# A change to a kernel

A Trainium2 kernel in raw Bass. Each change is traced through the code before it is run; then its result is given, and at the end why.

## The inputs

From the reference program:

~~~python
D_MODEL = 2048
BATCH = 1
SEQ = 256
DEPTH = 2
N_A_LAYERS = DEPTH // 2
N_B_LAYERS = DEPTH - N_A_LAYERS
EPS = 1e-6
MOD_INIT = 0.1
N_MOD = 6
CHUNK = 128
SGU_WIDTH = 2 * D_MODEL
SGU_GROUPS = 16
SGU_GROUP_DIM = SGU_WIDTH // SGU_GROUPS
D_FF = 11 * D_MODEL // 4
CONV_W = 3
N_HEADS = 16
HEAD_DIM = D_MODEL // N_HEADS
N_KV = 4
GROUP = N_HEADS // N_KV
N_BRANCH = 3
N_KV_TENSORS = 2 * N_BRANCH
CMP_LEN = 32
CMP_STRIDE = 16
SLC_LEN = 64
SLC_TOPK = 16
N_FORCED_LOCAL = 2
WINDOW = 512
Q_BLOCK = 128
NEG_INF = -1e30
FORCE_BONUS = 1e4
kernel_name = 'yoco_sgu_nsa_hybrid'
~~~

The reference program's inputs, by name, type and shape:

~~~text
x: float32 [1, 256, 2048]
c: float32 [1, 2048]
mod_w: float32 [2, 2048, 12288]
mod_b: float32 [2, 12288]
norm_gain: float32 [2, 2, 2048]
ffn_w_up: float32 [2, 2048, 11264]
ffn_conv_w: float32 [2, 3, 11264]
ffn_conv_b: float32 [2, 11264]
ffn_w_down: float32 [2, 5632, 2048]
sgu_w_in: float32 [1, 2048, 8192]
sgu_v_gain: float32 [1, 4096]
sgu_w_s: float32 [1, 16, 128, 128]
sgu_b_s: float32 [1, 16, 128]
sgu_w_out: float32 [1, 4096, 2048]
kv_gain: float32 [2048]
kv_mod_w: float32 [2048, 4096]
kv_mod_b: float32 [4096]
w_kv: float32 [2048, 3072]
cmp_pos: float32 [2, 32, 128]
cmp_w1: float32 [2, 4096, 128]
cmp_w2: float32 [2, 128, 128]
k_gain: float32 [3, 128]
nsa_w_in: float32 [1, 2048, 2096]
nsa_q_gain: float32 [1, 128]
nsa_w_o: float32 [1, 2048, 2048]
~~~

## The kernel

This version passes the check below. Parts that the changes do not touch are left out, as marked.

~~~python
from contextlib import ExitStack
import numpy as np
import concourse.bass as bass
from concourse import mybir
P = 128
D = 2048
T = 256
KT = D // P
EPS = 1e-6
SGU_W = 2 * D
SGU_G = 16
D_FF = 11 * D // 4
FT = D_FF // P
NH, NKV, HD = 16, 4, 128
GRP = NH // NKV
CMP_LEN, CMP_STRIDE = 32, 16
NCMP = T // CMP_STRIDE - 1
NB = NKV * NCMP
NGATE = 3 * NH
BIG = 1e30
COLS = 512
TPC = COLS // P
KPP = 4
PIECE = KPP * COLS
SUB = PIECE // 2
# ... lines 26 to 46 left out
PAT = {
    "P0": "sssEsEsEsssE",
    "P2": "sssEsEsEsmssEm",
    "P3": "sssEsEsEsmmssEm",
    "D0": "sssEsEsEsEss",
    "D3": "sssEsEsEsmmEssm",
    "F2": "sssEsEsEsEssmm",
# ... lines 54 to 64 stand in the diff
    return QUARTERS * READY_QUARTER + sum(2 if j in GAIN_OF else 1 for j in range(2, k + 1))
def mod_place(m):
    if m < 2 * KT:
        quarter, r = divmod(m, 2 * KT // QUARTERS)
        return r // TPC, TPC * quarter + r % TPC
    return divmod(m, KT)
class Chunk:
    def __init__(self, kind, loc, pattern, source):
        self.kind, self.loc, self.pattern, self.source = kind, loc, pattern, source
        self.tokens = PAT[pattern]
# ... lines 75 to 88 stand in the diff
    for layer in range(2):
        if layer == 1:
            phases.append(("kv", [Chunk(k, j, p, ("kv", j)) for k, j, p in (
                ("kvf", 0, "F3"), ("kvf", 1, "P3"), ("kvf", 2, "P3"), ("kvt", 3, "P3"), ("kvf", 4, "P3"),
                ("kvt", 5, "P3"))]))
            phases.append(("q", [Chunk("q", 0, "F3", ("q", 0))]))
            phases.append(("cmp", [Chunk("cmp", 0, "P0", ("cmp", 0))]))
            phases.append(("q1", [Chunk("q", 1 + i, "P3", ("q", 0)) for i in range(3)]))
            phases.append(("gate", [Chunk("gate", 0, "G1", ("gate", 0))]))
            add("wo", ["dn"], 4, "P3", ("wo", 0))
        for part, (ups, up_pat, dn_pat) in enumerate(
                ((4, "P2", "P3"), (4, "P2", "P3"), (3, "P2", "Q1")) if layer == 0 else
# ... lines 101 to 107 stand in the diff
    count = dict(c=0, G=0, S=0, M=0, zlo=0, zsum=0, tap2=0, tap1=0, conv=0, gated=0, prod=0, ahi=0, alo=0, xup=0,
                 vread=0, moved=0)
    every, mod_end = [], []
    for name, chunks in phases:
        for ch in chunks:
            ch.in_looped = is_looped(name, chunks)
            ch.n = dict(count)
            ch.piece_of, ch.kinds_of = [], []
            halves = 0
            for tok in ch.tokens:
                if tok == "m" or (tok == "s" and halves % 2 == 0):
                    ch.kinds_of.append("m" if tok == "m" else "w")
                halves += tok == "s"
                if tok != "E":
                    ch.piece_of.append(len(ch.kinds_of) - 1)
# ... lines 123 to 134 left out
            count["c"] += 1
            if k in ("ua", "uv", "u", "kvf", "q", "cmp", "gate"):
                count["zlo"] += 1
                count["zsum"] += 1
            if k in ("ua", "uv"):
                count["tap2"] += 1
                count["tap1"] += 1
                count["conv"] += 1
            if k in ("ua", "u"):
                count["gated"] += 1
            if k in ("uv", "u"):
                count["prod"] += 1
                count["ahi"] += 1
                count["alo"] += 1
            if k == "dn":
# ... lines 150 to 163 stand in the diff
        return "xlow", TPC * (ch.n["xup"] + 1)
    return "zsum", ch.n["zsum"] + 1
class At:
    def __init__(self, first, second=None, it=None, back=0):
        self.first, self.second, self.it, self.back = first, second, it, back
    def val(self, f):
# ... lines 170 to 177 left out
def walk(eng, phases, step):
    prev = None
    for name, chunks in phases:
# ... lines 181 to 183 left out
        for i, ch in enumerate(straight):
# ... lines 185 to 193 left out
PHASES, EVERY, TOTAL, MOD_END = plan()
BY_NAME = dict(PHASES)
ORDER = {ch.n["c"]: ch for ch in EVERY}
def build(nc, io, stop=None):
    phases = PHASES
    if stop is not None:
        names = [n for n, _ in PHASES]
        phases = PHASES[:names.index(stop)]
# ... lines 202 to 204 left out
    with ctx:
# ... lines 206 to 223 left out
        temp = sb("temp", [P, 2, TPC * T])
# ... lines 225 to 231 left out
        vstat = sb("vstat", [P, 24])
        pick = sb("pick", [P, 2 * NH - 1])
        eps = sb("eps", [P, 1])
        banks = ctx.enter_context(nc.psum_tensor("banks", [P, 8, 512], F32))
# ... lines 236 to 251 left out
        def sem(name):
            return ctx.enter_context(nc.semaphore(name))
        raw_loaded = [sem(f"raw_loaded{s}") for s in range(RAW_SLOTS)]
        hi_ready = sem("hi_ready")
        stream = sem("stream")
        sub_done = sem("sub_done")
# ... lines 258 to 284 left out
        h_ready = sem("h_ready")
# ... lines 286 to 289 left out
        conv = sem("conv")
        gated = sem("gated")
        prod = sem("prod")
        ahi = sem("ahi")
        alo = sem("alo")
# ... lines 295 to 300 stand in the diff
        vrstd = sem("vrstd")
        vrec = sem("vrec")
        masked = sem("masked")
        wsn = sem("wsn")
        mixed = sem("mixed")
# ... lines 306 to 341 left out
        read_sems = {"vread": vread, "zsum": zsum, "xlow": xlow}
# ... lines 343 to 346 left out
        H_OF = {"head": (SH1_0, SC1_0, True), "up00": (SH2_0, SC2_0, True), "kv": (SH_KV, SC_KV, True),
                "q": (SH1_1, SC1_1, False), "up10": (SH2_1, SC2_1, True)}
        H_ORDER = [n for n, _ in PHASES if n in H_OF]
        STAT_ORDER = [n for n in H_ORDER if H_OF[n][2]]
        FINISHED = {"sgu_o0": [G1_0], "sgu_o1": [SH2_0], "up00": [SC2_0], "dn00": [G2_0],
                    "up01": [SH_KV], "up02": [SC_KV], "kv": [SH1_1, SC1_1], "wo": [G1_1, SH2_1], "up10": [SC2_1],
# ... lines 353 to 355 left out
        PHASE_OF = {}
        for pname, chunks in PHASES:
            for ch in chunks:
                PHASE_OF[id(ch)] = pname
        X_FROM = {"up00": "sgu_o1", "kv": "dn02", "up10": "wo"}
        def h_index(name):
# ... lines 362 to 367 stand in the diff
            else:
                which, value = free_rule(cur.first)
                step = free_rule(cur.second)[1] - value
                value = value - step * (1 + cur.back) + cur.it * step
            eng.wait_ge(read_sems[which], value)
        def stages_at(name, cur, first, e):
            if cur.first.kind == "vh":
# ... lines 375 to 378 left out
        def done_wait(eng, prev):
            eng.wait_ge(sub_done, prev.val(lambda c: c.n["S"] + c.nsub))
# ... lines 381 to 406 left out
        def attention_act(act):
# ... lines 408 to 412 left out
            act.activation(sq_c, kcmp[:, :], ACT.Square).then_inc(cmp_keys_squared, 1)
# ... lines 414 to 419 left out
            act.wait_ge(zsum, BY_NAME["gate"][0].n["zsum"] + 1)
            act.activation(gates_t, gates_t, ACT.Sigmoid).then_inc(gates_ready, 1)
            for i in range(len(UNITS) + 4):
# ... lines 423 to 434 left out
                if 1 <= i <= len(UNITS):
# ... lines 436 to 438 left out
                    for b, (o, n) in enumerate(((0, NCMP), (16, keys), (16 + T, keys))):
                        part = scores(j)[:, o:o + n]
                        last = act.activation(part, part, ACT.Exp, bias=neg_max[:, 3 * j + b:3 * j + b + 1],
                                              accum_out=denom[:, 3 * j + b:3 * j + b + 1])
                    last.then_inc(exp_ready, 1)
# ... lines 444 to 456 left out
        def attention_dve(dve):
# ... lines 458 to 475 left out
            for b, k in ((1, k_slc), (2, k_win)):
                last = dve.scalar_tensor_tensor(
# ... lines 478 to 480 left out
            last.then_inc(keys_normed, 1)
# ... lines 482 to 490 left out
            for i in range(len(UNITS) + 4):
                if i < len(UNITS):
# ... lines 493 to 500 left out
                    dve.scalar_tensor_tensor(out=short, in0=dist[:, 0:NCMP], scalar=-slopes[h], in1=short,
                                             op0=ALU.mult, op1=ALU.add).then_inc(scores_biased, 1)
# ... lines 503 to 534 left out
        def attention_pool(pool):
            for j in range(len(UNITS)):
                keys = P * (UNITS[j][1] + 1)
                pool.wait_ge(coef_ready, j + 1)
                for b, (o, n) in enumerate(((0, NCMP), (16, keys), (16 + T, keys))):
                    part = scores(j)[:, o:o + n]
                    last = pool.tensor_scalar(part, part, coef[:, 3 * j + b:3 * j + b + 1], None, ALU.mult)
                last.then_inc(weights_scaled, 1)
        def attention_pe(pe):
# ... lines 544 to 547 left out
            for g in range(NKV):
                last = pe.matmul(banks[0:NCMP, 6, HD * g:HD * (g + 1)],
                                 cmp_g[:, NB + NCMP * g:NB + NCMP * (g + 1)], small[:, C_W2 + HD:C_W2 + 2 * HD],
                                 start=True, stop=True, skip_group_check=True)
            last.then_inc(cmp_done, 1)
            pe.wait_ge(keys_squared, 1)
            for r in range(2 * NKV):
                last = pe.matmul(banks[0:16, 7, 0:T], pick[:, NH - 1 - r:2 * NH - 1 - r],
                                 squares[:, 4096 + T * r:4096 + T * (r + 1)], start=(r == 0),
                                 stop=(r == 2 * NKV - 1))
            last.then_inc(square_sums, 1)
            pe.wait_ge(cmp_keys_squared, 1)
            pe.matmul(banks[:, 5, 0:NB], ones[:, :], sq_c, start=True, stop=True).then_inc(square_sums, 1)
            pe.wait_ge(zsum, BY_NAME["q1"][-1].n["zsum"] + 1)
            for h in range(NH):
                if h % TPC == 0:
                    pe.wait_ge(queries_squared, h // TPC + 1)
                last = pe.matmul(banks[0:16, 1, 0:T], pick[:, NH - 1 - h:2 * NH - 1 - h],
                                 squares[:, T * h:T * (h + 1)], start=(h == 0), stop=(h == NH - 1))
            last.then_inc(square_sums, 1)
            pe.wait_ge(rms_inverted, 2)
            pe.wait_ge(zsum, BY_NAME["gate"][0].n["zsum"] + 1)
            for r in range(2 * NKV):
                last = pe.matmul(banks[:, 4 + r // 2, T * (r % 2):T * (r % 2 + 1)],
                                 ident[0:16, r:r + 1].to_broadcast([16, P]), r_k, start=True, stop=True,
                                 skip_group_check=True)
            last.then_inc(key_rms_spread, 1)
            pe.wait_ge(rms_inverted, 3)
            for qb in range(2):
                last = pe.transpose(banks[:, 2, 16 * qb:16 * (qb + 1)], r_q[:, P * qb:P * (qb + 1)],
                                    ident[0:16, 0:16])
            last.then_inc(query_rms_turned, 1)
            pe.wait_ge(gates_ready, 1)
            pe.wait_ge(keys_normed, 2)
            for qb in range(2):
                last = pe.transpose(banks[:, 7, NGATE * qb:NGATE * (qb + 1)], gates_t[:, P * qb:P * (qb + 1)],
                                    ident[0:NGATE, 0:NGATE])
            last.then_inc(gates_turned, 1)
# ... lines 586 to 632 left out
        def z_view(prev):
            kind = prev.first.kind
            if kind in ("ua", "uv"):
# ... lines 636 to 638 left out
            if kind == "q":
                o = TPC * T * prev.first.loc
                return q_raw[:, o:o + TPC * T].rearrange("p (j t) -> p j t", j=TPC)
            dst = {0: kc0, 1: vc0, 2: k_slc, 4: k_win}[prev.first.loc]
            return dst.rearrange("p (j t) -> p j t", j=4)
        def local(prev):
            phase = BY_NAME[PHASE_OF[id(prev.first)]]
            c0 = 0 if prev.first.kind == "v" else phase[0].n["c"]
            per = 2 if prev.first.kind in ("ua", "uv") else 1
            return prev.val(lambda c: (c.n["c"] - c0) // per)
        def act_tiles(prev):
# ... lines 650 to 655 stand in the diff
            name = PHASE_OF[id(prev.first)]
            layer, part = int(name[2]), int(name[3])
            k = local(prev)
            base = (C_CONVB + layer * 2 * FT) if tap is None else C_CONVW + (layer * 3 + tap) * 2 * FT
            base += (FT if prev.first.kind == "uv" else 0) + 16 * part + j
            return small[:, base + 4 * k:base + 4 * k + 1] if isinstance(k, int) else \
# ... lines 662 to 665 left out
        def mix_weights(dve):
            dve.wait_ge(vsq, 16)
            dve.tensor_reduce(vstat[:, 16:18], vstat[:, 0:16].rearrange("p (n c) -> p n c", n=2), AX.X, ALU.add) \
                .then_inc(vred, 1)
            dve.wait_ge(vred, 1)
            dve.tensor_scalar(vstat[:, 20:22], vstat[:, 16:18], 1.0 / SGU_W, EPS, ALU.mult, ALU.add) \
# ... lines 672 to 674 left out
            dve.reciprocal(vstat[:, 22:24], vstat[:, 18:20]).then_inc(vrec, 1)
            dve.wait_ge(vrec, 1)
            dve.wait_ge(masked, 1)
            for n in range(2):
                dve.tensor_scalar(w_sn[:, n, :, :], w_sT, vstat[:, 22 + n:23 + n], None, ALU.mult).then_inc(wsn, 1)
        def mix_tiles(dve, g):
            dve.wait_ge(mix_loaded, 32)
            for ct in range(SGU_W // P):
                dve.wait_ge(mixed, ct + 1)
                dve.scalar_tensor_tensor(
# ... lines 685 to 687 left out
                    op0=ALU.mult, op1=ALU.add).then_inc(sv_ready, 1)
        block = ctx.enter_context(nc.Block())
        @block.sync
        def _(sp):
            def first_pieces(slots):
                for s in slots:
                    sp.dma_start(raw[:, s, :], io["stream"][s * P:(s + 1) * P, :]).then_inc(raw_loaded[s], 16)
# ... lines 695 to 700 left out
            with sp.Fori(1, full) as i:
                for s in range(RAW_SLOTS):
                    sp.wait_ge(stream, i * (2 * RAW_SLOTS) + (2 * (s + 1) - 2 * RAW_SLOTS))
                    sp.dma_start(raw[:, s, :], io["stream"][bass.ds(i * (RAW_SLOTS * P) + s * P, P), :]) \
                        .then_inc(raw_loaded[s], 16)
            for g in range(full * RAW_SLOTS, n_pieces):
                sp.wait_ge(stream, 2 * (g - RAW_SLOTS + 1))
                sp.dma_start(raw[:, g % RAW_SLOTS, :], io["stream"][g * P:(g + 1) * P, :]) \
                    .then_inc(raw_loaded[g % RAW_SLOTS], 16)
            last = phases[-1][1]
# ... lines 711 to 717 left out
        def _(act):
# ... lines 719 to 722 left out
            for q in range(QUARTERS):
                if q >= 2:
                    act.wait_ge(x_squares_read, q - 1)
                act.activation(temp[:, q % 2, :], x[:, TPC * q:TPC * (q + 1), :].rearrange("p k t -> p (k t)"),
                               ACT.Square).then_inc(x_squared, 1)
# ... lines 728 to 731 left out
            def split_hi(cur, u, tok):
                off, chunk = cur.first.piece_of[tok], cur.first
                slot = cur.static(lambda c: (c.n["G"] + off) % RAW_SLOTS)
                out = cur.static(lambda c: (c.n["S"] + u) % SPLIT_SLOTS)
                act.wait_ge(raw_loaded[slot], cur.val(lambda c: 16 * ((c.n["G"] + off) // RAW_SLOTS + 1)))
                if cur.second is not None or chunk.n["S"] + u >= SPLIT_SLOTS:
                    act.wait_ge(sub_done, cur.val(lambda c: c.n["S"] + u - SPLIT_SLOTS + 1))
# ... lines 739 to 744 stand in the diff
                    k = STAT_ORDER.index(name)
                    act.wait_ge(xhalf, 3 * k)
                    for j in range(TPC):
                        act.wait_ge(xlow, TPC * BY_NAME[X_FROM[name]][3].n["xup"] + j + 1)
                        act.activation(y4[:, j, :], x[:, 3 * TPC + j, :], ACT.Square).then_inc(squared, 1)
                    act.wait_ge(summed, k + 1)
# ... lines 751 to 755 left out
                for kt in tiles:
                    act.wait_ge(normed, KT * i + kt + 1)
                    act.activation(h_op[:, kt, 0:T], temp8[:, kt % 8, :], ACT.Identity, bias=vec(shift, kt)) \
                        .then_inc(h_hi, 1)
            def evacuate(e, name, cur, prev, first):
                kind = prev.first.kind
                g = group(prev)
                if e == 0 and kind in ("ua", "uv", "u", "kvf", "q", "cmp", "gate"):
                    done_wait(act, prev)
# ... lines 765 to 777 left out
                    act.activation(out, src, ACT.Copy).then_inc(zlo, 1)
# ... lines 779 to 789 left out
                if e == 1 and kind == "u":
                    act.wait_ge(zsum, prev.val(lambda c: c.n["zsum"] + 1))
                    act.activation(gt, y, ACT.Gelu_apprx_tanh).then_inc(gated, 1)
                if e == 3 and kind in ("uv", "u"):
                    act.wait_ge(prod, prev.val(lambda c: c.n["prod"] + 1))
                    act.activation(act_tiles(prev)[:, :, 0:T], y4, ACT.Copy).then_inc(ahi, 1)
                if e == 1 and kind == "cmp":
                    act.wait_ge(zsum, prev.val(lambda c: c.n["zsum"] + 1))
                    act.activation(cmp_g[:, :], cmp_g[:, :], ACT.Gelu_apprx_tanh).then_inc(cmp_gelu, 1)
                if e == 2 and kind == "cmp":
                    act.activation(squares[:, 4096:6144], scratch[:, 4096:6144], ACT.Square).then_inc(keys_squared, 1)
                done_q = 0 if kind == "cmp" else prev.first.loc if kind == "q" and prev.first.loc else None
                if e == 2 and done_q is not None:
                    act.wait_ge(zsum, prev.first.n["zsum"] + 1)
# ... lines 804 to 827 stand in the diff
                    act.activation(dst.rearrange("p (n c) -> p n c", n=2), banks[:, g:g + 2, :], ACT.Copy) \
                        .then_inc(vread, 1)
                if e == 3 and name == "kv" and not first and cur.first.loc in (3, 4):
                    i = cur.first.loc - 3
                    act.wait_ge(blk, i + 1)
                    act.activation(blk_view(i)[:, :, 0:NB], blocks.rearrange("p (l n) -> p l n", l=CMP_LEN),
                                   ACT.Copy).then_inc(blk_hi, 1)
                if e == 3 and first and name == "sgu_u0":
                    act.wait_ge(vmean, 1)
                    act.activation(vstat[:, 18:20], vstat[:, 20:22], ACT.Sqrt).then_inc(vrstd, 1)
                if e == 3 and first and name == "wo":
# ... lines 839 to 850 stand in the diff
                            quarter = cur.first.loc
                            make_h(name, range(TPC * quarter, TPC * (quarter + 1)), first,
                                   READY_QUARTER * (quarter + 1))
                        for stage in stages_at(name, cur, first, e):
                            evacuate(stage, name, cur, prev, first)
                        if first and name in H_OF and name != "head":
                            make_h(name, h_tiles(e), H_OF[name][2] and e == 0, ready_after(H_OF[name][1]))
                        e += 1
            walk(act, phases, step)
        @block.vector
        def _(dve):
# ... lines 862 to 867 left out
            def split_lo(cur, u, tok):
# ... lines 869 to 873 left out
                half = (u % 2) * SUB
                dve.tensor_tensor(w_lo[:, out, 0:n], raw[:, slot, half:half + n], w_hi[:, out, 0:n].bitcast(F32),
                                  ALU.subtract).then_inc(stream, 2 if chunk.kind == "gate" else 1)
            def mod_piece(cur, m, tok):
                off = cur.first.piece_of[tok]
                slot = cur.static(lambda c: (c.n["G"] + off) % RAW_SLOTS)
                dve.wait_ge(raw_loaded[slot], cur.val(lambda c: 16 * ((c.n["G"] + off) // RAW_SLOTS + 1)))
                looped = cur.first.in_looped
                slice_, kt = mod_place(cur.first.n["M"] + m)
                column = KT * slice_ + kt
# ... lines 884 to 887 left out
                dve.tensor_tensor_reduce(raw[:, slot, :], raw[:, slot, :], c_all[:, :], 1.0, 0.0, ALU.mult, ALU.add,
                                         out).then_inc(stream, 2)
                of_chunk = cur.first.kinds_of.count("m")
                if m == of_chunk - 1:
                    if looped:
                        dve.wait_ge(stream, cur.val(lambda c: 2 * (c.n["G"] + off + 1)))
                        first_column = cur.val(lambda c: c.n["M"])
# ... lines 895 to 900 stand in the diff
                    if MOD_END[k]["moved"]:
# ... lines 902 to 908 stand in the diff
                    .then_inc(mod_ready, 1)
                if k in GAIN_OF:
                    g = C_GAIN + KT * GAIN_OF[k] + lo
                    dve.wait_ge(mod_ready, ready - 1)
                    dve.scalar_tensor_tensor(out=out, in0=out, scalar=1.0, in1=small[:, g:g + n], op0=ALU.add,
# ... lines 914 to 917 left out
            def make_h(name, tiles, fresh, ready):
                i = h_index(name)
                shift, scale, _ = H_OF[name]
# ... lines 921 to 928 left out
                def norm(kt):
                    if kt >= 8:
                        dve.wait_ge(h_ready, KT * i + kt - 7)
                    elif i:
                        dve.wait_ge(h_ready, KT * i)
                    dve.scalar_tensor_tensor(out=temp8[:, kt % 8, :], in0=x[:, kt, :], scalar=vec(scale, kt),
                                             in1=rstd[:, :], op0=ALU.mult, op1=ALU.mult).then_inc(normed, 1)
                def low(kt):
                    dve.wait_ge(h_hi, KT * i + kt + 1)
                    dve.scalar_tensor_tensor(out=h_op[:, kt, T:HILO], in0=temp8[:, kt % 8, :],
                                             scalar=vec(shift, kt), in1=h_op[:, kt, 0:T].bitcast(F32),
                                             op0=ALU.add, op1=ALU.subtract).then_inc(h_ready, 1)
# ... lines 941 to 946 left out
            def evacuate(e, name, cur, prev, first):
# ... lines 948 to 951 left out
                if e == 0 and kind in ("ua", "uv", "u", "kvf", "q", "cmp", "gate"):
# ... lines 953 to 959 left out
                    dve.tensor_tensor(out, src, out, ALU.add).then_inc(zsum, 1)
                if e == 1 and kind in ("ua", "uv"):
                    dve.wait_ge(zeroed, 1)
                    for j in range(TPC):
                        dve.wait_ge(tap2, prev.val(lambda c: TPC * c.n["tap2"]) + j + 1)
                        dve.scalar_tensor_tensor(
                            out=y4[:, j, :], in0=zpad[:, j, 1:1 + T], scalar=conv_col(prev, 1, j),
                            in1=y4[:, j, :], op0=ALU.mult, op1=ALU.add).then_inc(tap1, 1)
                    for j in range(TPC):
                        dve.wait_ge(tap1, prev.val(lambda c: TPC * c.n["tap1"]) + j + 1)
                        last = dve.scalar_tensor_tensor(
                            out=y4[:, j, :], in0=zpad[:, j, 0:T], scalar=conv_col(prev, 0, j),
                            in1=y4[:, j, :], op0=ALU.mult, op1=ALU.add)
                    last.then_inc(conv, 1)
                whole = first and name in H_OF
                if kind == "dn" and (e == 0 or e == 1 and not whole):
# ... lines 976 to 980 left out
                    for part, j in UPDATES["all" if whole else e]:
# ... lines 982 to 985 left out
                        else:
                            done_wait(dve, prev)
                        kt = TPC * prev.first.loc + j
                        dve.scalar_tensor_tensor(
                            out=x[:, kt, :], in0=banks[:, g + j, T * part:T * (part + 1)], scalar=vec(gate, kt),
                            in1=x[:, kt, :], op0=ALU.mult, op1=ALU.add).then_inc(xlow if part else xup, 1)
                if kind == "uv" and first and e == 2:
# ... lines 993 to 995 left out
                if kind == "uv" and first and e == 3:
# ... lines 997 to 1000 left out
                if e == 3 and first and name == "sgu_u0":
                    mix_weights(dve)
                if e == 3 and first and name == "wo":
                    attention_dve(dve)
            def step(name, cur, prev, first):
                u = m = e = 0
# ... lines 1007 to 1012 stand in the diff
                        m += 1
                        if name == "head" and first and m == 6:
                            invert_rms(0)
                    else:
                        if first and e == 0:
                            for k in FINISHED.get(name, []):
                                mod_vector(k)
                        if name == "head":
                            if first:
                                dve.wait_ge(small_loaded, 16)
                            for k in (SH1_0, SC1_0):
                                mod_vector(k, cur.first.loc)
                            quarter = cur.first.loc
                            make_h(name, range(TPC * quarter, TPC * (quarter + 1)), first,
                                   READY_QUARTER * (quarter + 1))
# ... lines 1028 to 1038 left out
        def _(pool):
# ... lines 1040 to 1043 left out
            def sum_squares(k, q):
# ... lines 1045 to 1048 left out
                pool.wait_ge(xlow, TPC * (BY_NAME[X_FROM[name]][q].n["xup"] + 1))
# ... lines 1050 to 1056 left out
                pool.tensor_tensor(gt[:, 512:1024], y[:, 0:512], y[:, 512:1024], ALU.add).then_inc(xhalf, 1)
                pool.wait_ge(xhalf, n + 1)
                pool.tensor_tensor(gt[:, 256:512], gt[:, 512:768], gt[:, 768:1024], ALU.add).then_inc(xquarter, 1)
# ... lines 1060 to 1062 left out
                else:
                    pool.tensor_tensor(gt[:, 0:256], gt[:, 0:256], gt[:, 256:512], ALU.add).then_inc(xsum, 1)
# ... lines 1065 to 1067 left out
            def step(name, cur, prev, first):
                kind = prev.first.kind if prev else None
                if kind == "u" or kind == "uv" and not first:
# ... lines 1071 to 1074 left out
                    else:
                        half = int(PHASE_OF[id(prev.first)][-1])
# ... lines 1077 to 1088 left out
                if name == "kv" and not first and cur.first.loc in (3, 4):
                    i = cur.first.loc - 3
                    src = (kc0, vc0)[i]
                    pool.wait_ge(zsum, BY_NAME["kv"][i].n["zsum"] + 1)
                    if i:
                        pool.wait_ge(blk_lo, 1)
                    else:
                        pool.wait_ge(h_ready, KT * (h_index("kv") + 1))
                    for g in range(NKV):
                        token = src[:, g * T:(g + 1) * T].rearrange("p (n l) -> p l n", l=CMP_STRIDE)
                        for part in range(2):
                            c0 = C_POS + CMP_LEN * i + CMP_STRIDE * part
                            last = pool.tensor_tensor(
# ... lines 1102 to 1106 left out
                    last.then_inc(blk, 1)
# ... lines 1108 to 1114 left out
        def _(pe):
            def operand_wait(name, u):
# ... lines 1117 to 1120 left out
                if name in H_OF and name != "head":
                    pe.wait_ge(h_ready, KT * h_index(name) + 2 * (u + 1))
# ... lines 1123 to 1128 left out
                elif name.startswith("sgu_o"):
                    pe.wait_ge(alo, BY_NAME["sgu_u" + name[-1]][need - 1].n["alo"] + 1)
# ... lines 1131 to 1136 left out
            for q in range(QUARTERS):
                pe.wait_ge(x_squared, q + 1)
                for j in range(TPC):
                    last = pe.matmul(banks[:, 0, 0:T], ones[:, :], temp[:, q % 2, T * j:T * (j + 1)],
                                     start=(q == 0 and j == 0), stop=(q == QUARTERS - 1 and j == TPC - 1))
                last.then_inc(summed if q == QUARTERS - 1 else x_squares_read, 1)
            def step(name, cur, prev, first):
# ... lines 1144 to 1150 left out
                if first and name in H_OF and H_OF[name][2] and name != "head":
# ... lines 1152 to 1154 left out
                    for j in range(TPC):
                        pe.wait_ge(squared, TPC * (k - 1) + j + 1)
                        last = pe.matmul(banks[:, 0, 0:T], ones[:, :], y[:, T * j:T * (j + 1)], start=False,
                                         stop=(j == TPC - 1))
                    last.then_inc(summed, 1)
                operand = h_op if name in ("head", "sgu_v", "sgu_u0", "sgu_u1", "kv", "q", "q1", "gate") or \
                    name.startswith("up") else act_op
                u = 0
                for tok, t in enumerate(cur.first.tokens):
                    if t != "s":
                        continue
                    off = cur.first.piece_of[tok]
                    slot = cur.static(lambda c: (c.n["S"] + u) % SPLIT_SLOTS)
                    pe.wait_ge(stream, cur.val(lambda c: 2 * (c.n["G"] + off) + u % 2 + 1))
                    if first:
# ... lines 1170 to 1177 stand in the diff
                            for k in range(2):
# ... lines 1179 to 1188 stand in the diff
                        lo = w_lo[:, slot, 0:KT * NGATE].rearrange("p (k c) -> p k c", k=KT)
                        for kt in range(KT):
                            pe.matmul(banks[0:NGATE, g, :], hi[:, kt, :], operand[:, kt, :], start=(kt == 0),
                                      stop=False, skip_group_check=True)
                            last = pe.matmul(banks[0:NGATE, g, 0:T], lo[:, kt, :], operand[:, kt, 0:T],
                                             start=False, stop=(kt == KT - 1), skip_group_check=True)
                    elif kind == "cmp":
                        hi = w_hi[:, slot, :].rearrange("p (l c) -> p l c", l=8)
                        lo = w_lo[:, slot, :].rearrange("p (l c) -> p l c", l=8)
                        i = u // 4
                        for k in range(8):
                            row = 8 * (u % 4) + k
                            rows = blk_view(i)[:, row, :]
                            pe.matmul(banks[:, g + i, 0:2 * NB], hi[:, k, :], rows, start=(row == 0), stop=False,
                                      skip_group_check=True)
                            last = pe.matmul(banks[:, g + i, 0:NB], lo[:, k, :], rows[:, 0:NB], start=False,
                                             stop=(row == CMP_LEN - 1), skip_group_check=True)
                    else:
                        hi = w_hi[:, slot, :].rearrange("p (k c) -> p k c", k=2)
                        lo = w_lo[:, slot, :].rearrange("p (k c) -> p k c", k=2)
                        last_kt = 2 * cur.first.nsub - 1
                        for j in range(TPC):
                            for k in range(2):
                                kt = 2 * u + k
                                pe.matmul(banks[:, g + j, :], hi[:, k, P * j:P * (j + 1)], operand[:, kt, :],
                                          start=(kt == 0), stop=False, skip_group_check=True)
                                last = pe.matmul(banks[:, g + j, 0:T], lo[:, k, P * j:P * (j + 1)],
                                                 operand[:, kt, 0:T], start=False, stop=(kt == last_kt),
                                                 skip_group_check=True)
                            if kind == "dn" and u == cur.first.nsub - 1 and j < TPC - 1:
                                last.then_inc(tile_done, 1)
                    last.then_inc(sub_done, 1)
                    u += 1
            def mix_pe(g):
                pe.wait_ge(vread, 8)
                for ct in range(SGU_W // P):
                    if ct >= 4:
                        pe.wait_ge(sv_ready, ct - 3)
                    for n in range(2):
                        if ct == 0:
                            pe.wait_ge(wsn, n + 1)
                        last = pe.matmul(banks[:, g + ct % 4, P * n:P * (n + 1)], sv[:, ct, P * n:P * (n + 1)],
                                         w_sn[:, n, ct // 2, :], start=True, stop=True, skip_group_check=True)
                    last.then_inc(mixed, 1)
                pe.wait_ge(sv_ready, SGU_W // P)
            walk(pe, phases, step)
def stream_pieces(a):
# ... lines 1236 to 1242 left out
    def weights(ch):
        s, i = ch.source, ch.loc
        if s not in cache:
# ... lines 1246 to 1260 left out
            elif s[0] == "kv":
# ... lines 1262 to 1265 left out
                cache[s] = cut(a["nsa_w_o"][0])
            elif s[0] == "cmp":
                cache[s] = a["cmp_w1"].reshape(2, 2, 16, P, HD).transpose(0, 1, 3, 2, 4).reshape(1, 4, P, PIECE)
            elif s[0] == "gate":
                g = a["nsa_w_in"][0][:, D:].reshape(KT, P, NGATE).transpose(1, 0, 2).reshape(P, KT * NGATE)
                cache[s] = np.zeros((1, 1, P, PIECE), np.float32)
# ... lines 1272 to 1278 stand in the diff
            return w[ch.loc]
        return w[i]
    for _, chunks in PHASES:
        for ch in chunks:
            g, m, q = ch.n["G"], ch.n["M"], 0
            w = weights(ch) if ch.source else None
            for kind in ch.kinds_of:
                if kind == "m":
                    slice_, kt = mod_place(m)
                    name, block = MODS[slice_]
                    o = D * block + P * kt
# ... lines 1290 to 1339 left out
~~~

## The check

Each version is built for the chip and then run in the instruction-level simulator with its race detector on. The run must end, and the outputs must be finite and agree with the reference within bounds. A version can fail by a data race, a semaphore race, a deadlock, NaN or inf, wrong values, a read of memory that it has not written, or a refusal by the build. The simulator fills memory that was never written with NaN and refuses most reads of bytes that still belong to an earlier tile. The race detector takes semaphore waits and drains, with what follows from them, as order. Queue order serves between TensorE's matmuls and transposes, except in the row-tile case below; on another engine it does not order a compute instruction's write after an earlier compute instruction's read, whatever the distance. It also counts as data races, when nothing orders them, two engines on one PSUM bank and 32-partition quadrant, reads included; two matmuls from different row tiles of one tiling mode into one bank and quadrant; and two Pool instructions in which different Q7 cores both read or both write the same 16 partitions, the cores being counted from each operand's start partition. A wait on an engine's compute instruction covers its earlier compute instructions. Most reads of SBUF or PSUM bytes last written under another tensor's name are refused, padding included.

## Change 1, to the kernel above

~~~diff
--- before.py
+++ after.py
@@ -54,11 +54,21 @@
     "F3": "sssEsEsEsEssmmm",
     "Q0": "sssEEsEsEs",
     "Q1": "sssEEsEsEsm",
-    "H0": "mmmmmmmmE" + 4 * "ssmm",
-    "H": "E" + 4 * "ssmm",
-    "H3": "Essssssss",
+    "H0": "mmmmmmmmE" + 4 * "ssm",
+    "H": 4 * "ssm",
+    "HE": "E" + 4 * "ssm",
     "G1": "smmE",
 }
+HALF_SETS = [(0, 0, "H0"), (1, 0, "H"), (1, 1, "HE"), (0, 1, "H"), (0, 2, "HE"), (1, 2, "H"), (1, 3, "HE"),
+             (0, 3, "H")]
+RUN_ENDS = [0, 2, 4, 6, 7]
+RUN_STARTS = [0, 1, 3, 5, 7]
+EVACUATE_V, FINISH_V = {}, {}
+for run, hs in enumerate(RUN_ENDS):
+    for i in range(4):
+        for table_, at in ((EVACUATE_V, 8 * hs + 2 * i + 4), (FINISH_V, 8 * hs + 2 * i + 5)):
+            key = ("head", at // 8, at % 8) if at < 64 else ("sgu_u0", 0, at - 64)
+            table_.setdefault(key, []).append((run, hs, i))
 QUARTERS = 4
 READY_QUARTER = 3
 def ready_after(k):
@@ -75,14 +85,15 @@
         self.nsub = self.tokens.count("s")
         self.n = {}
 def is_looped(name, chunks):
-    return len(chunks) >= 6 and name != "kv"
+    return len(chunks) >= 6 and name not in ("kv", "head")
 def plan():
     phases = []
     def add(name, kinds, count, pattern, source):
         phases.append((name, [Chunk(kinds[i % len(kinds)], i // len(kinds), pattern, source)
                               for i in range(count)]))
-    phases.append(("head", [Chunk("vh", i, p, ("sgu_v", 0)) for i, p in enumerate(("H0", "H", "H", "H3"))]))
-    phases.append(("sgu_v", [Chunk("v", 4 + i, "P3", ("sgu_v", 0)) for i in range(4)]))
+    phases.append(("head", [Chunk("vh", quarter, p, ("sgu_v", 0)) for _, quarter, p in HALF_SETS]))
+    for hs, ch in enumerate(phases[0][1]):
+        ch.hs, ch.half = hs, HALF_SETS[hs][0]
     for half in range(2):
         add(f"sgu_u{half}", ["u"], 4, "P3", ("sgu_u", half))
         add(f"sgu_o{half}", ["dn"], 4, "P3", ("sgu_out", half))
@@ -101,7 +112,9 @@
                 ((4, "P2", "P0"), (4, "P0", "P0"), (3, "P0", "Q0"))):
             add(f"up{layer}{part}", ["ua", "uv"], 2 * ups, up_pat, ("up", layer, part))
             if part == 0:
-                phases[-1][1][0] = Chunk("ua", 0, "F2", ("up", layer, part))
+                phases[-1][1][0] = Chunk("ua", 0, "F2" if layer else "F3", ("up", layer, part))
+            if layer == 0:
+                phases[-1][1][1] = Chunk("uv", 0, "P3", ("up", layer, part))
             add(f"dn{layer}{part}", ["dn"], 4, dn_pat, ("down", layer, part))
             if dn_pat in ("P0", "P3"):
                 phases[-1][1][0] = Chunk("dn", 0, "D" + dn_pat[1], ("down", layer, part))
@@ -150,14 +163,12 @@
                 count["xup"] += 1
             if k in ("v", "kvt"):
                 count["vread"] += 1
-            if k == "vh" and ch.loc == QUARTERS - 1:
-                count["vread"] += 4
+            if k == "vh":
+                count["vread"] += 1
             every.append(ch)
     assert count["M"] == len(MODS) * KT
     return phases, every, count, mod_end
 def free_rule(ch):
-    if ch.kind == "vh":
-        return "vread", {2: 1, 3: 3}[ch.loc]
     if ch.kind in ("v", "kvt"):
         return "vread", ch.n["vread"] + 1
     if ch.kind == "dn":
@@ -295,6 +306,8 @@
         xup = sem("xup")
         xlow = sem("xlow")
         vread = sem("vread")
+        v_copied = sem("v_copied")
+        v_added = sem("v_added")
         vsq = sem("vsq")
         vred = sem("vred")
         vmean = sem("vmean")
@@ -362,6 +375,9 @@
             return H_ORDER.index(name)
         def free_wait(eng, cur):
             if cur.first.kind == "vh":
+                return
+            if PHASE_OF[id(cur.first)] == "sgu_u0" and cur.first.loc < 2:
+                eng.wait_ge(v_added, 10 + 2 * cur.first.loc)
                 return
             if cur.second is None:
                 which, value = free_rule(ORDER[cur.first.n["c"] - 2])
@@ -650,6 +666,8 @@
             k = local(prev)
             return act_op[:, TPC * k:TPC * k + TPC, :] if isinstance(k, int) else \
                 act_op[:, bass.ds(k * TPC, TPC), :]
+        def v_bank(i, n):
+            return banks[:, 2 * i + n, :].rearrange("p (c t) -> p c t", t=P)
         def v_tiles(k, n):
             return sv[:, 4 * k:4 * k + 4, P * n:P * (n + 1)]
         def conv_col(prev, tap, j):
@@ -739,6 +757,30 @@
                 n = KT * NGATE if chunk.kind == "gate" else SUB
                 half = (u % 2) * SUB
                 act.activation(w_hi[:, out, 0:n], raw[:, slot, half:half + n], ACT.Copy).then_inc(hi_ready, 1)
+            def evacuate_v(run, hs, i):
+                k = 4 * BY_NAME["head"][hs].half + i
+                if run < 2:
+                    act.wait_ge(sub_done, 8 * hs + 2 * i + 2)
+                    for n in range(2):
+                        last = act.activation(v_tiles(k, n), v_bank(i, n), ACT.Copy)
+                    last.then_inc(v_copied, 1)
+                if run >= 3:
+                    act.wait_ge(v_added, 4 * (run - 2) + i + 1)
+                    for n in range(2):
+                        last = act.activation(v_tiles(k, n), v_tiles(k, n), ACT.Gelu_apprx_tanh)
+                    last.then_inc(vread, 1)
+            def square_v(run, hs, i):
+                if run < 3:
+                    return
+                k = 4 * BY_NAME["head"][hs].half + i
+                done = 4 * (run - 3) + i
+                act.wait_ge(h_ready, KT)
+                act.wait_ge(vread, done + 1)
+                for n in range(2):
+                    if done:
+                        act.wait_ge(vsq, 2 * done + n - 1)
+                    act.activation(temp[:, n, 0:COLS].rearrange("p (c t) -> p c t", t=P), v_tiles(k, n),
+                                   ACT.Square, accum_out=vstat[:, k + 8 * n:k + 8 * n + 1]).then_inc(vsq, 1)
             def make_h(name, tiles, fresh, ready):
                 i = h_index(name)
                 if fresh and name != "head":
@@ -804,24 +846,6 @@
                     o = TPC * T * done_q
                     act.activation(squares[:, o:o + TPC * T], q_raw[:, o:o + TPC * T], ACT.Square) \
                         .then_inc(queries_squared, 1)
-                v_chunks = [(prev.first.n["c"], g)] if kind == "v" else \
-                    [(k, 2 * k) for k in range(4)] if kind == "vh" and prev.first.loc == QUARTERS - 1 else []
-                if e == 0 and v_chunks:
-                    done_wait(act, prev)
-                    for k, bank in v_chunks:
-                        for n in range(2):
-                            last = act.activation(v_tiles(k, n),
-                                                  banks[:, bank + n, :].rearrange("p (c t) -> p c t", t=P),
-                                                  ACT.Gelu_apprx_tanh)
-                        last.then_inc(vread, 1)
-                if e == 2:
-                    for k, _ in v_chunks:
-                        act.wait_ge(vread, k + 1)
-                        for n in range(2):
-                            if k:
-                                act.wait_ge(vsq, 2 * k + n - 1)
-                            act.activation(temp[:, n, 0:COLS].rearrange("p (c t) -> p c t", t=P), v_tiles(k, n),
-                                           ACT.Square, accum_out=vstat[:, k + 8 * n:k + 8 * n + 1]).then_inc(vsq, 1)
                 if e == 0 and kind == "kvt":
                     done_wait(act, prev)
                     dst = v_slc if prev.first.loc == 3 else v_win
@@ -839,12 +863,18 @@
                     attention_act(act)
             def step(name, cur, prev, first):
                 u, e = 0, 0
-                if first and name == "sgu_v":
+                if name == "head" and cur.first.hs == 5:
                     act.dma_start(w_sT, io["w_s"].rearrange("p (g t) -> p g t", g=SGU_G)).then_inc(mix_loaded, 16)
                     act.dma_start(b_sb, io["b_s"].rearrange("p (g t) -> p g t", g=SGU_G)).then_inc(mix_loaded, 16)
                 for tok, t in enumerate(cur.first.tokens):
                     if t == "s":
                         split_hi(cur, u, tok)
+                        if name in ("head", "sgu_u0"):
+                            hs = cur.first.hs if name == "head" else cur.first.loc
+                            for what in FINISH_V.get((name, hs, u), []):
+                                square_v(*what)
+                            for what in EVACUATE_V.get((name, hs, u), []):
+                                evacuate_v(*what)
                         u += 1
                     elif t == "E":
                         if name == "head":
@@ -895,6 +925,19 @@
                         dst = mod_sums[:, first_column:first_column + of_chunk] if isinstance(first_column, int) \
                             else mod_sums[:, bass.ds(first_column, of_chunk)]
                         dve.tensor_copy(dst, mod_col[:, 0:of_chunk]).then_inc(mod_moved, 1)
+            def add_v(run, hs, i):
+                if run < 2:
+                    return
+                half = BY_NAME["head"][hs].half
+                dve.wait_ge(sub_done, 8 * hs + 2 * i + 2)
+                if run == 4:
+                    dve.wait_ge(v_added, i + 1)
+                else:
+                    dve.wait_ge(v_copied, 4 * half + i + 1)
+                for n in range(2):
+                    part = v_tiles(4 * half + i, n)
+                    last = dve.tensor_tensor(part, v_bank(i, n), part, ALU.add)
+                last.then_inc(v_added, 1)
             def mod_vector(k, quarter=None):
                 if quarter is None:
                     dve.wait_ge(stream, 2 * (MOD_END[k]["piece"] + 1))
@@ -902,7 +945,7 @@
                         dve.wait_ge(mod_moved, MOD_END[k]["moved"])
                     lo, n, ready = 0, KT, ready_after(k)
                 else:
-                    dve.wait_ge(stream, 2 * (BY_NAME["head"][quarter].n["G"] + (0 if quarter else 2 * TPC)))
+                    dve.wait_ge(stream, 2 * (BY_NAME["head"][2 * quarter].n["G"] + (0 if quarter else 2 * TPC)))
                     lo, n, ready = TPC * quarter, TPC, READY_QUARTER * (quarter + 1)
                 out = modv[:, k, lo:lo + n]
                 dve.tensor_tensor(out, out, small[:, C_MODB + KT * k + lo:C_MODB + KT * k + lo + n], ALU.add) \
@@ -1007,6 +1050,10 @@
                 for tok, t in enumerate(cur.first.tokens):
                     if t == "s":
                         split_lo(cur, u, tok)
+                        if name in ("head", "sgu_u0"):
+                            hs = cur.first.hs if name == "head" else cur.first.loc
+                            for what in EVACUATE_V.get((name, hs, u), []):
+                                add_v(*what)
                         u += 1
                     elif t == "m":
                         mod_piece(cur, m, tok)
@@ -1170,8 +1217,18 @@
                         operand_wait(name, u)
                     if kind in ("v", "kvt", "vh"):
                         pair, g = (u, g) if kind != "vh" else (2 * cur.first.loc + u % 2, 2 * (u // 2))
-                        if kind == "vh" and u < 2:
-                            pe.wait_ge(h_ready, 2 * (pair + 1))
+                        fresh_k, last_k = 0, KT - 1
+                        if kind == "vh":
+                            run = [r for r in range(5) if RUN_STARTS[r] <= cur.first.hs][-1]
+                            fresh_k = 4 * BY_NAME["head"][RUN_STARTS[run]].loc
+                            last_k = 4 * BY_NAME["head"][RUN_ENDS[run]].loc + 3
+                            if u < 2:
+                                pe.wait_ge(h_ready, 2 * (pair + 1))
+                            if run and cur.first.hs == RUN_STARTS[run] and u % 2 == 0:
+                                if run <= 2:
+                                    pe.wait_ge(v_copied, 4 * (run - 1) + u // 2 + 1)
+                                else:
+                                    pe.wait_ge(v_added, 4 * (run - 3) + u // 2 + 1)
                         hi = w_hi[:, slot, :].rearrange("p (k c) -> p k c", k=2)
                         lo = w_lo[:, slot, :].rearrange("p (k c) -> p k c", k=2)
                         for n in range(2):
@@ -1179,10 +1236,10 @@
                                 kt = 2 * pair + k
                                 a_hi, a_lo = (operand[:, kt, o + P * n:o + P * (n + 1)] for o in (0, T))
                                 out = banks[:, g + n, :]
-                                pe.matmul(out, a_hi, hi[:, k, :], start=(kt == 0), stop=False,
+                                pe.matmul(out, a_hi, hi[:, k, :], start=(kt == fresh_k), stop=False,
                                           skip_group_check=True)
                                 pe.matmul(out, a_hi, lo[:, k, :], start=False, stop=False, skip_group_check=True)
-                                last = pe.matmul(out, a_lo, hi[:, k, :], start=False, stop=(kt == KT - 1),
+                                last = pe.matmul(out, a_lo, hi[:, k, :], start=False, stop=(kt == last_k),
                                                  skip_group_check=True)
                     elif kind == "gate":
                         hi = w_hi[:, slot, 0:KT * NGATE].rearrange("p (k c) -> p k c", k=KT)
@@ -1272,7 +1329,7 @@
                 cache[s][0, 0, :, :KT * NGATE] = g
         w = cache[s]
         if ch.kind == "vh":
-            return w[0:4, i]
+            return w[4 * ch.half:4 * ch.half + 4, i]
         if ch.kind in ("ua", "uv"):
             return w[i, 0 if ch.kind == "ua" else 1]
         if ch.kind in ("kvf", "kvt"):
~~~

### Trace

1. Hunks in order.
- PAT: H0 becomes 8 m, E, then 4×"ssm"; H is 4×"ssm"; HE adds a leading E. HALF_SETS, RUN_ENDS, RUN_STARTS and two position tables are new.
- `is_looped` excludes head. Head has 8 "vh" chunks and sgu_v is gone.
- up00[0] becomes F3 in layer 0, and each layer 0 up phase gets P3 at index 1.
- `vread` counts one per vh; the vh rule in `free_rule` is removed.
- Semaphores `v_copied` and `v_added` are added.
- `free_wait` returns for vh and waits `v_added` for sgu_u0 locs 0 and 1.
- `v_bank` names banks 2i+n.
- ACT gains `evacuate_v` and `square_v` on sv, temp and vstat; the old v_chunks code goes. The w_sT and b_sb loads move to hs 5.
- DVE gains `add_v`, and `mod_vector` indexes head[2*quarter].
- PE gets new start and stop tiles and bank waits. The host slices w by half.

2. Modulation pieces. Old: head 16+8+8+0=32, sgu_v 4×3=12, total 44. New: head 12+7×4=40. up00 gains 1 from F3, and index 1 gains 1 in each of three phases: 44. The assertion `count["M"] == len(MODS) * KT` therefore still holds.

3. Is each quarter summed before its E? `mod_place` gives quarter q pieces 8q..8q+7. After hs0, 12 are done; after hs1, 16; hs2 opens with E for quarter 1. hs4 opens at 24 and hs6 at 32. The wait `BY_NAME["head"][2 * quarter].n["G"]` covers exactly the pieces before that chunk, all streamed earlier by DVE itself. No self-wait.

4. Do later `mod_vector` calls wait for pieces DVE has not reached? Cumulative m counts: head 40, sgu_u0 52, sgu_o0 64, sgu_u1 76, sgu_o1 88, up00 88+18=106, dn00 118, up01 135, dn01 147, up02 160, dn02 164. Taking the slices after the first two as filled in the order G1_0, SH2_0, SC2_0, G2_0, SH_KV, SC_KV, SH1_1, SC1_1 (the MODS list is left out), the needs are: G1_0 48 at sgu_o0 (52 done); SH2_0 64 at sgu_o1 (76); SC2_0 80 at up00 (88); G2_0 96 at dn00 (106); SH_KV 112 at up01 (118); SC_KV 128 at up02 (147); SH1_1 and SC1_1 160 at kv (164). All are met.

5. Loops in the up phases. Chunks repeat as ua, uv. Chunk 1 now has 7 pieces where chunk 3 has 6. Does a back-extrapolated `prev` break? Printed uses of prev take S, c, zsum, tap1, tap2, prod and S+nsub; nsub is 8 in P2, P3, F2 and F3. No printed use takes G through `prev`, and the looped P2 pair still steps 12 pieces. The loop split in `walk` is left out; chunk 0 already differed and kinds alternate, so a first pair run straight is consistent. Width: looped chunks now use `mod_col[:, 0:of_chunk]` with of_chunk=3, where 2 was the old maximum. The declaration of mod_col is left out, so this cannot be decided.

6. PE runs. Run 0 is hs0 (half 0, kt 0–3); run 1 hs1–2 (half 1, kt 0–7); run 2 hs3–4 (half 0, kt 4–11); run 3 hs5–6 (half 1, kt 8–15); run 4 hs7 (half 0, kt 12–15). `fresh_k` is 0,0,4,8,12 and `last_k` 3,7,11,15,15. Half 0 gets 0–3, 4–11, 12–15; half 1 gets 0–7, 8–15. Every tile is added once. Per the Trainium skill's PSUM page, a `first_mm` matmul clears its whole bank's bits; each group owns its bank, so no other open group is hit.

7. Bank reuse. Run 1 at sub 8+2i waits v_copied i+1 (run 0's copies); run 2 waits 4+i+1 (run 1's). Run 3 waits v_added i+1 (run 2's); run 4 waits 4+i+1 (run 3's). sgu_u0 chunk 0 uses banks 0–3 and waits 10, which is run 4's i=0,1 (values 9, 10); chunk 1 waits 12. Each evacuation waits `sub_done, 8 * hs + 2 * i + 2`, so both subs of i have finished. PE moves on to banks 2(i+1) meanwhile, so no engine pair shares a bank. ACT reads banks only in runs 0 and 1, DVE only in 2–4, with PE between.

8. sv ordering. Run 2's add waits v_copied i+1; run 3's waits 4+i+1. Run 4's waits `v_added, i + 1`, a semaphore on DVE's own earlier write. Gelu on ACT waits v_added 5+i for run 3 and 9+i for run 4, the matching adds. Incrementing only on n=1 is enough, as a wait on an engine's compute instruction covers its earlier compute instructions. Each tile has a copy before its first add, so no NaN is read. The add takes one PSUM input, legal on VectorE.

9. Deadlock by positions. `at` = 8hs+2i+4 means ACT and DVE have split sub `at` and wait for subs up to at−3. Run 0: at 4,6,8,10; PE sub 14 waits v_copied 4, given at 10 after subs 0–7. Run 2: DVE at 36..42; PE sub 40 waits v_added 1, given at 36. Run 4: at 60, 62, then 64 and 66, which are sgu_u0 chunk 0 subs 0 and 2. PE sub 64 waits v_added 10, given at 62 from subs up to 59. Sub 72 waits 12, given at 66. At 52 ACT waits for DVE's add, and the hi_ready through 52 and `v_copied` 5 that DVE needs from ACT are already issued. No cycle.

10. Squares. They run at 53..59 and 61..67, all in hs6, hs7 or sgu_u0 chunk 0. Is temp, presumably the store of temp8, still in use? `act.wait_ge(h_ready, KT)` follows quarter 3's last `low`, which itself waited h_hi, so both readers are finished. Reuse of temp[:, n] waits `vsq, 2 * done + n - 1`: for done=4, n=0 that is 7, the previous n=0 square. vsq totals 16, meeting `dve.wait_ge(vsq, 16)`; columns k+8n cover 0–15. vread reaches 8 from four Gelus in run 3 and four in run 4, so `pe.wait_ge(vread, 8)` and later counts agree.

11. Host slice. `w[4 * ch.half:4 * ch.half + 4, i]` gives four column blocks at piece `quarter`, matching `pair = 2*loc + u%2` and the banks of u//2.

12. Removed phase. Chunk count is still 8 before sgu_u0, so bank parity is unchanged. With prev of kind vh, the printed evacuate branches that test prev's kind do nothing. The site that raises `masked`, the values that `stages_at` returns, and any alias of w_sT or of sv, which is now written earlier, are left out.

13. Weighing: no fault follows from the printed lines. The riskiest new access is PE's restart of a bank whose partial sum is being added into sv; it closes with `pe.wait_ge(v_added, 4 * (run - 3) + u // 2 + 1)`. Residual doubt lies in mod_col's width and hidden references to sgu_v. The forecast is a pass.

Verdict before the run: it passes the check (chance of passing: 76 in 100).

### Result

The version passed the check. It also gave the right result on a Trainium2 chip.

## Why change 1 passed

A near version deadlocked:

~~~text
DeadlockException: Deadlock detected!
simulate(): machine quiescent with 25 timeline(s) still parked — deadlock:
  Core 0: DVE waits for an instruction of its own.
  The program has branches, so an instruction said to be still to come may never run.
  Core 0: DVE is stuck at I-8310 (EventSemaphore, just before kernel.py:950): stream (Sem105) is 993 and must be >= 1002. DVE I-8369 (TensorTensor, kernel.py:904) would add 1, but comes 30 instructions after this wait, on the same engine; 190 more instructions would add to it.
  Core 0: 
~~~

From that version to this one:

~~~diff
--- before.py
+++ after.py
@@ -113,5 +113,6 @@
             add(f"up{layer}{part}", ["ua", "uv"], 2 * ups, up_pat, ("up", layer, part))
             if part == 0:
-                phases[-1][1][0] = Chunk("ua", 0, "F3", ("up", layer, part))
+                phases[-1][1][0] = Chunk("ua", 0, "F2" if layer else "F3", ("up", layer, part))
+            if layer == 0:
                 phases[-1][1][1] = Chunk("uv", 0, "P3", ("up", layer, part))
             add(f"dn{layer}{part}", ["dn"], 4, dn_pat, ("down", layer, part))
~~~

The deciding place is `"up10": [SC2_1]`, whose `mod_vector` runs at the first E of up10. DVE there waits on `stream` for modulation pieces that DVE itself sums, so those pieces must come before that E, which with F2 or F3 as the first chunk means in earlier chunks.

The new head holds 40 modulation pieces where head plus sgu_v held 44. The new `if layer == 0:` line puts back one piece in each of up00, up01 and up02, and F3 adds one in up00. So 208 pieces are done before up10. With SC2_1 as the thirteenth vector (MODS is left out), 13×16 = 208 are needed: zero slack.

The near version spent two of its four extra pieces in up10 itself. The total still came to 224, satisfying `assert count["M"] == len(MODS) * KT`, but only 206 were done before up10. Its 208th is the second m of up10's first F3 chunk, after that chunk's E.

The message fits exactly. Counting pieces gives 495 before up10; `stream` is 990, plus three s tokens, 993. The 208th modulation piece is piece 500, so `2 * (MOD_END[k]["piece"] + 1)` is 1002. "DVE waits for an instruction of its own." The rule comes from the code and the message: a queue cannot pass a wait that only its own later instructions satisfy.

The trace in hindsight. The forecast was right. Step 4 asked the deciding question, but its list ends at "SH1_1 and SC1_1 160 at kv (164)". It never tested the printed entries for wo and up10: G1_1 and SH2_1 need 176 and 192 with 196 done, and SC2_1 needs 208 with 208 done. That last one is the exact fit on which the near version failed. Step 2's total of 44 would have held there too.

Step 4's vector order, step 5's `mod_col` width, step 10's "presumably the store of temp8" and step 12's sites rested on left-out lines. The passing run settles the width for the check, and the chip gave the right result. Steps 6 to 9 recount correctly.

To carry over. When a change moves pieces of an in-order stream between phases, compare the running count with the need at every consuming wait through the last phase; an unchanged total does not show that each piece comes before its own engine's wait.
